# A change to a kernel

A Trainium2 kernel in raw Bass. Each change is traced through the code before it is run; then its result is given, and at the end why.

## The inputs

From the reference program:

~~~python
D_MODEL = 1024
BATCH = 1
SEQ = 512
DEPTH = 2
RMS_EPS = 1e-6
SSD_D_INNER = D_MODEL
SSD_HEAD_DIM = 64
SSD_HEADS = SSD_D_INNER // SSD_HEAD_DIM
SSD_GROUPS = 2
SSD_HEADS_PER_GROUP = SSD_HEADS // SSD_GROUPS
SSD_STATE = 128
SSD_CONV = 4
SSD_CONV_DIM = SSD_D_INNER + 2 * SSD_GROUPS * SSD_STATE
SSD_CHUNK = 128
SSD_NORM_EPS = 1e-5
RET_HEADS = 4
RET_QK_DIM = D_MODEL // 2
RET_V_DIM = D_MODEL
RET_QK_HEAD = RET_QK_DIM // RET_HEADS
RET_V_HEAD = RET_V_DIM // RET_HEADS
RET_CHUNK = 128
ROPE_BASE = 10000.0
IN_WIDTHS = (SSD_D_INNER, SSD_CONV_DIM, SSD_HEADS, RET_QK_DIM, RET_QK_DIM, RET_V_DIM, RET_V_DIM)
IN_PROJ_DIM = SSD_D_INNER + SSD_CONV_DIM + SSD_HEADS + 2 * RET_QK_DIM + 2 * RET_V_DIM
MIX_WIDTH = SSD_D_INNER + RET_V_DIM
RWKV_HEAD = 64
RWKV_HEADS = D_MODEL // RWKV_HEAD
RWKV_DECAY_LORA = 64
RWKV_A_LORA = 64
RWKV_GATE_LORA = 160
RWKV_LN_EPS = 64e-5
MOE_GROUPS = 4
MOE_EXPERTS_PER_GROUP = 4
MOE_EXPERTS = MOE_GROUPS * MOE_EXPERTS_PER_GROUP
~~~

The reference program's inputs, by name, type and shape:

~~~text
x: float32 [1, 512, 1024]
norm_mix_w: float32 [2, 1024]
norm_ffn_w: float32 [2, 1024]
norm_final_w: float32 [1024]
w_in_e: float32 [1, 1024, 5648]
ssd_conv_w: float32 [1, 4, 1536]
ssd_conv_b: float32 [1, 1536]
ssd_dt_bias: float32 [1, 16]
ssd_a_log: float32 [1, 16]
ssd_d: float32 [1, 16]
ssd_norm_w: float32 [1, 1024]
w_out_e: float32 [1, 2048, 1024]
rw_mu: float32 [1, 6, 1024]
rw_wr: float32 [1, 1024, 1024]
rw_wk: float32 [1, 1024, 1024]
rw_wv: float32 [1, 1024, 1024]
rw_wo: float32 [1, 1024, 1024]
rw_w0: float32 [1, 1024]
rw_w1: float32 [1, 1024, 64]
rw_w2: float32 [1, 64, 1024]
rw_a0: float32 [1, 1024]
rw_a1: float32 [1, 1024, 64]
rw_a2: float32 [1, 64, 1024]
rw_g1: float32 [1, 1024, 160]
rw_g2: float32 [1, 160, 1024]
rw_kk: float32 [1, 1024]
rw_ka: float32 [1, 1024]
rw_rk: float32 [1, 16, 64]
rw_lnx_w: float32 [1, 1024]
rw_lnx_b: float32 [1, 1024]
moe_wg: float32 [2, 1024, 4]
moe_bg: float32 [2, 4]
moe_we: float32 [2, 1024, 16]
moe_be: float32 [2, 16]
moe_w1: float32 [2, 16, 1024, 512]
moe_w3: float32 [2, 16, 1024, 512]
moe_w2: float32 [2, 16, 512, 1024]
~~~

## The kernel

This version passes the check below. Parts that the changes do not touch are left out, as marked.

~~~python
from contextlib import ExitStack
import concourse.bass as bass
import numpy as np
from concourse import mybir
ALU = mybir.AluOpType
ACT = mybir.ActivationFunctionType
F32 = mybir.dt.float32
I32 = mybir.dt.int32
U32 = mybir.dt.uint32
AX = mybir.AxisListType
P = 128
SEQ, D = 512, 1024
NT = SEQ // P
KD = D // P
HALF = 512
# ... lines 16 to 22 left out
W_HEADS, W_HD, W_LORA, G_LORA = 16, 64, 64, 160
# ... lines 24 to 58 left out
    before = (i[:, None] < i[None, :])
# ... lines 60 to 74 left out
    half = R_QK // 2
# ... lines 76 to 99 left out
    def __init__(self, engine, sem):
        self.engine, self.sem, self.n = engine, sem, 0
# ... lines 102 to 110 left out
    def wait(self, n=None):
        self.engine.wait_ge(self.sem, self.n if n is None else n)
    def link(self, ins):
        self.add(ins)
        self.wait()
class Trunk:
    def __init__(self, nc):
        self.nc, self.phase_semaphores = nc, []
    def semaphore(self, name):
        self.phase_semaphores.append(self.nc.alloc_semaphore(name))
        return self.phase_semaphores[-1]
    def recycle_semaphores(self):
        self.nc.clear_and_free_semaphores(self.phase_semaphores)
        self.nc.all_engine_barrier()
        self.phase_semaphores = []
def wide(ap, *shape):
    return ap.to_broadcast(list(shape))
class Norm:
    def __init__(self, t, tag, w_col, xn, ut, ms, banks, used=(None,) * NT):
        self.t, self.w_col, self.xn, self.ut, self.ms, self.banks, self.used = t, w_col, xn, ut, ms, banks, used
        self.s_ms, self.s_root, self.s_inv = (t.semaphore(f"{tag}_{n}") for n in ("ms", "root", "inverse"))
        self.s_xn, self.s_tr, self.s_ev = (t.semaphore(f"{tag}_{n}") for n in ("xn", "transposed", "evacuated"))
# ... lines 133 to 136 left out
    def root(self, act, m):
        act.wait_ge(self.s_ms, m + 1)
        self.t.nc.scalar.activation(self.ms[:, m:m + 1], self.ms[:, m:m + 1], ACT.Sqrt, bias=self.t.eps[:, 0:1]).then_inc(self.s_root, 1)
    def squares(self, act, m, ready):
        act.wait_ge(ready, 2 * m + 2)
        self.t.nc.scalar.activation(self.xn[:, m, :], self.t.h[:, m, :], ACT.Square, accum_out=self.ms[:, m:m + 1]).then_inc(self.s_ms, 1)
# ... lines 143 to 148 left out
    def scale(self, act, m):
        act.wait_ge(self.s_inv, m + 1)
        self.t.nc.scalar.activation(self.xn[:, m, :], self.t.h[:, m, :], ACT.Copy, scale=self.ms[:, m:m + 1]).then_inc(self.s_xn, 1)
# ... lines 152 to 156 left out
    def transposes(self, pe, m):
        t = self.t
        pe.wait_ge(self.s_xn, m + 1)
        if self.used[m] is not None:
            pe.wait_ge(self.s_ev, 2 * (self.used[m] + 1))
        for k in range(KD):
            mm = t.nc.tensor.transpose(t.bank[self.banks[m][k // 4]][:, (k % 4) * P:(k % 4 + 1) * P], self.xn[:, m, k * P:(k + 1) * P], t.ident)
            if k % 4 == 3:
                mm.then_inc(self.s_tr, 1)
    def evacuate(self, dve, m):
        for b in range(2):
            dve.wait_ge(self.s_tr, 2 * m + b + 1)
            self.t.nc.vector.tensor_tensor(self.ut[:, 4 * b:4 * b + 4, m * P:(m + 1) * P],
                                           self.t.bank[self.banks[m][b]][:, :].rearrange("p (k n) -> p k n", k=4),
                                           wide(self.w_col[:, 4 * b:4 * b + 4].unsqueeze(2), P, 4, P), ALU.mult).then_inc(self.s_ev, 1)
class Combine:
    def __init__(self, t, layer, y):
        self.t, self.y = t, y
        self.s_y = [t.semaphore(f"combine{layer}_row{i}") for i in range(2 * NT)]
        self.s_add = t.semaphore(f"combine{layer}_added")
# ... lines 177 to 192 left out
def norm_phase(t, tag, w_col, xn, ut, loading=False, combine=None):
    nc = t.nc
    with ExitStack() as c:
        ms = c.enter_context(nc.sbuf_tensor(f"{tag}_ms", [P, NT], F32))
        norm = Norm(t, tag, w_col, xn, ut, ms, [(2 * m, 2 * m + 1) for m in range(NT)])
        rows = Combine(t, *combine) if combine else None
        block = c.enter_context(nc.Block())
        if combine:
            @block.gpsimd
            def _(pool):
                rows.gathers(pool)
# ... lines 204 to 220 left out
        def _(act):
            for m in range(NT):
                if combine:
                    norm.squares(act, m, rows.s_add)
                    norm.root_of_sum(act, m)
                else:
                    norm.root(act, m)
                if m:
                    norm.scale(act, m - 1)
            norm.scale(act, NT - 1)
        @block.tensor
        def _(pe):
            if loading:
                pe.wait_ge(t.s_const, 2 * 16)
            for m in range(NT):
                norm.transposes(pe, m)
# ... lines 237 to 239 left out
        block = c.enter_context(nc.Block())
        @block.sync
        def _(sp):
            for m in range(NT):
                sp.dma_start(t.h[:, m, :], a["x"][0, m * P:(m + 1) * P, :]).then_inc(t.s_x[m], 16)
            for n in range(2):
                _, c0, width = IN_CHUNKS[n]
                sp.dma_start(t.ring[n % 2][:, :, 0:width], a["w_in_e"][0].rearrange("(k p) n -> p k n", p=P)[:, :, c0:c0 + width]
                             ).then_inc(t.s_win[n % 2], 16)
        @block.scalar
        def _(act):
            act.dma_start(t.common[:, :], a["common"]).then_inc(t.s_const, 16)
            act.dma_start(t.cols[:, :], a["cols"]).then_inc(t.s_const, 16)
            act.dma_start(t.l0c[:, :], a["layer0"]).then_inc(t.s_more, 16)
            act.dma_start(t.rows[:, :], wide(a["rows"], P, N_ROWS)).then_inc(t.s_more, 16)
            act.dma_start(t.router[:, :, :, :], a["router"]).then_inc(t.s_more, 16)
        @block.vector
        def _(dve):
            nc.vector.memset(t.zero[:, :], 0.0)
            for i, eps in enumerate((RMS_EPS, 1e-5, LN_EPS)):
                nc.vector.memset(t.eps[:, i:i + 1], eps)
def in_proj_phase(t, a, ut, xbc, xc, z, g, v, q, k, dt, bt, qr, kr, qt, kt, kd, tmp, a_dt, nacum, cum, ecum, ea):
# ... lines 262 to 266 left out
    parts = tmp[:, 0].rearrange("p m h d -> p (m h d)")[:, 0:SEQ]
    quarters = P // ROUTER_ROWS
    turns = [("B", i) for i in range(S_GROUPS * NT // 4)] + [(name, h) for name in ("qr", "kr") for h in range(R_HEADS)]
    steps, end = [], []
    for n, (kind, _, _) in enumerate(IN_CHUNKS):
# ... lines 272 to 280 left out
    with ExitStack() as c:
        s_parts = t.semaphore("in_dt_parts")
        s_pe = t.semaphore("in_group")
        s_ev = t.semaphore("in_evacuated")
        s_pad = t.semaphore("in_pad")
        s_dve = t.semaphore("in_dve")
# ... lines 287 to 292 left out
        s_sum = t.semaphore("in_sum")
        s_cum = t.semaphore("in_cum")
        block = c.enter_context(nc.Block())
        @block.sync
        def _(sp):
            for n in range(2, len(IN_CHUNKS)):
                sp.wait_ge(s_pe, end[n - 2])
                _, c0, width = IN_CHUNKS[n]
                sp.dma_start(t.ring[n % 2][:, :, 0:width], win[:, :, c0:c0 + width]).then_inc(t.s_win[n % 2], 16)
# ... lines 302 to 383 left out
        def _(pool):
            for b in range(XG_TILES):
                if b % 4 == 0:
                    pool.wait_ge(s_pe, 4 + 6 * (b // 4))
                pool.dma_start(t.xg[b * P:(b + 1) * P, :], t.zero[:, :]).then_inc(t.s_clear, 16)
# ... lines 389 to 457 left out
        block = c.enter_context(nc.Block())
        @block.tensor
        def _(pe):
            for n, (m, b) in enumerate(todo):
                for j in range(4):
                    mm = nc.tensor.transpose(t.bank[n][:, j * P:(j + 1) * P], xc[:, 4 * b + j, m * P:(m + 1) * P], t.ident)
                mm.then_inc(s_tr, 1)
        @block.scalar
        def _(act):
            for n, (m, b) in enumerate(todo):
                if b == 0:
                    act.wait_ge(s_tr, n + 1)
                    nc.scalar.activation(xs[:, m, 0:HALF], t.bank[n][:, :], ACT.Copy)
        @block.vector
        def _(dve):
            for n, (m, b) in enumerate(todo):
                if b:
                    dve.wait_ge(s_tr, n + 1)
                    nc.vector.tensor_copy(xs[:, m, HALF:D], t.bank[n][:, :])
def retention_phase(t, qt, kt, kd, v, g, s, state, yraw, y):
    nc = t.nc
    gamma = [1.0 - 2.0 ** (-5.0 - h) for h in range(R_HEADS)]
    with ExitStack() as c:
        s_qk = t.semaphore("ret_scores")
        s_msk = t.semaphore("ret_masked")
        s_y = t.semaphore("ret_y")
        s_up = t.semaphore("ret_update")
        s_st = t.semaphore("ret_state")
        s_raw = t.semaphore("ret_raw")
        s_ms = t.semaphore("ret_ms")
        s_rs = t.semaphore("ret_rs")
        ss = c.enter_context(nc.sbuf_tensor("ret_ss", [P, NT, R_HEADS], F32))
        block = c.enter_context(nc.Block())
# ... lines 491 to 521 left out
        def _(act):
            for m in range(NT):
                act.wait_ge(s_y, m + 1)
                for h in range(R_HEADS):
                    o = t.bank[2 + 2 * (m % 2) + h // 2][:, (h % 2) * R_V:(h % 2 + 1) * R_V]
                    nc.scalar.activation(yraw[:, m, h * R_V:(h + 1) * R_V], o, ACT.Copy,
                                         scale=t.l0c[:, L0_QDEC + h:L0_QDEC + h + 1]).then_inc(s_raw, 1)
            act.wait_ge(s_ms, NT * R_HEADS)
            nc.scalar.activation(ss[:, :, :], ss[:, :, :], ACT.Sqrt, bias=t.eps[:, 0:1]).then_inc(s_rs, 1)
        @block.vector
        def _(dve):
            table = t.l0c[:, L0_RET:L0_RET + R_HEADS * P].rearrange("p (h n) -> p h n", h=R_HEADS)
            def squares(m):
                dve.wait_ge(s_raw, R_HEADS * (m + 1))
                for h in range(R_HEADS):
                    hs = slice(h * R_V, (h + 1) * R_V)
                    nc.vector.tensor_tensor_reduce(y[:, m, hs], yraw[:, m, hs], yraw[:, m, hs], 1.0 / R_V, 0.0, ALU.mult, ALU.add,
                                                   ss[:, m, h:h + 1]).then_inc(s_ms, 1)
            def norm(m):
# ... lines 541 to 572 left out
def ssd_phase(t, xc, xs, bt, z, dt, a_dt, nacum, ecum, e, xdt, xde, state, decayed, y1, y, next_weights):
    nc = t.nc
    steps = [(m, gr) for m in range(NT) for gr in range(S_GROUPS)]
    w = S_HPG * S_HD
    nh = NT * S_HEADS
    with ExitStack() as c:
        s_seg = t.semaphore("ssd_segments")
        s_e = t.semaphore("ssd_decays")
# ... lines 581 to 584 left out
        s_y = t.semaphore("ssd_y")
        s_h = t.semaphore("ssd_state")
        s_t = t.semaphore("ssd_y_read")
        s_dve = t.semaphore("ssd_dve")
        s_pool = t.semaphore("ssd_pool")
        s_skip = t.semaphore("ssd_skip")
        s_ms = t.semaphore("ssd_ms")
        s_rs = t.semaphore("ssd_rs")
        ss = c.enter_context(nc.sbuf_tensor("ssd_ss", [P, len(steps)], F32))
        block = c.enter_context(nc.Block())
        @block.sync
        def _(sp):
            for n in range(2):
                sp.dma_start(t.ring[n], next_weights[n]).then_inc(t.s_wout[n], 16)
# ... lines 599 to 639 left out
        def _(act):
            for u, (m, gr) in enumerate(steps):
# ... lines 642 to 644 left out
                for h in range(S_HPG):
                    col = m * S_HEADS + gr * S_HPG + h
                    nc.scalar.activation(e[:, u % 2, h, :], t.bank[h // 4][:, (h % 4) * P:(h % 4 + 1) * P], ACT.Exp,
                                         bias=nacum[:, col:col + 1]).then_inc(s_e, 1)
# ... lines 649 to 720 left out
def proj_phase(t, tag, srcs, scales, mt, chunks, ring, w_sem, ffn_layer):
    nc = t.nc
    n_half = len(srcs)
    with ExitStack() as c:
        s_tr = t.semaphore(f"{tag}_transposed")
        s_ev = t.semaphore(f"{tag}_evacuated")
        s_pe = t.semaphore(f"{tag}_group")
        s_add = t.semaphore(f"{tag}_added")
        s_use = t.semaphore(f"{tag}_chunk_used")
        norm = ffn_norm(t, c, ffn_layer, [(2 * (m % 2), 2 * (m % 2) + 1) for m in range(NT)], (None, None, 0, 1))
        block = c.enter_context(nc.Block())
        banks = n_half * KD
        @block.sync
        def _(sp):
            for n in range(2, len(chunks)):
                half, part = divmod(n - 2, n_half)
                if part == n_half - 1:
                    sp.wait_ge(s_pe, NT * (half + 1))
                else:
                    sp.wait_ge(s_use, half + 1)
                sp.dma_start(ring[n % 2], chunks[n]).then_inc(w_sem[n % 2], 16)
            norm.store(sp, ffn_layer)
        @block.tensor
        def _(pe):
# ... lines 745 to 751 left out
            for n in range(len(chunks)):
                half, part = divmod(n, n_half)
# ... lines 754 to 767 left out
        def _(act):
            for n in range(0, banks):
                act.wait_ge(s_tr, n + 1)
                sc = scales[n // KD]
                nc.scalar.activation(mt[:, n, :], t.bank[n % 8][:, :], ACT.Copy,
                                     scale=1.0 if sc is None else sc[:, n % KD:n % KD + 1]).then_inc(s_ev, 1)
# ... lines 774 to 793 left out
    chain.link(nc.vector.scalar_tensor_tensor(out=cand, in0=cand, scalar=-32.0, in1=wide(iota.unsqueeze(1), *shape),
                                              op0=ALU.mult, op1=ALU.add))
    chain.link(nc.vector.tensor_reduce(least, cand, AX.X, ALU.min))
    chain.link(nc.vector.tensor_tensor(onehot, cand, wide(least.unsqueeze(2), *shape), ALU.is_equal))
def ffn_norm(t, c, layer, banks, used):
    A = views(t, AT_FFN, [("ut", (KD, SEQ)), ("xn", (NT, D))])
    ms = c.enter_context(t.nc.sbuf_tensor(f"ffn{layer}_ms", [P, NT], F32))
    return Norm(t, f"ffn{layer}", t.col(f"ffn{layer}"), A["xn"], A["ut"], ms, banks, used)
def moe(t, a, layer):
# ... lines 803 to 814 left out
    with ExitStack() as c:
        sem = lambda n: t.semaphore(f"moe{layer}_{n}")
# ... lines 817 to 824 left out
        s_half, s_y, s_ye, s_st = sem("w2_used"), sem("y"), sem("y_evacuated"), sem("y_stored")
# ... lines 826 to 839 left out
        parts = sb("parts", [P, SEQ])
# ... lines 841 to 845 left out
        pairs, begun = sb("pair_of", [P, TABLE]), sb("begun", [P, TABLE])
# ... lines 847 to 850 left out
        block = c.enter_context(nc.Block())
        rows = t.xg[0:2 * REGION, :].rearrange("(a r) (h n) -> h a r n", a=2, h=2)
        halves = t.xrows.rearrange("r (h n) -> (r h) n", h=2)
        before, ones = t.common[:, C_BEFORE:C_BEFORE + P], t.common[:, C_ONES:C_ONES + P]
# ... lines 855 to 1145 left out
def rwkv_proj_phase(t, a, ut, xj, sg, lora, weights, sigma, ag, r, k, v, g, kkn, sq, root, tmp, keep, u):
    nc = t.nc
    DOWN, UP, R0, G1, K0_, V0_, G2 = 0, 1, 17, 25, 27, 35, 43
    order = (1, 4, 0, 5, 2, 3)
# ... lines 1150 to 1155 left out
    low, top = slice(0, W_LORA), slice(W_LORA, P)
# ... lines 1157 to 1160 left out
    with ExitStack() as c:
        sem = lambda n: t.semaphore(f"rw_{n}")
        s_w = [sem(f"weights{i}") for i in range(2)]
        s_lora, s_gate = sem("lora_loaded"), sem("gate_loaded")
        s_scaled, s_tanh = sem("mix_scaled"), sem("tanh")
        s_xj, s_pe, s_ev, s_one, s_dve = sem("mix"), sem("group"), sem("evacuated"), sem("one_minus_mu"), sem("proj_dve")
        s_sq, s_sum, s_max, s_root, s_inv = (sem(n) for n in ("key_squares", "key_sums", "key_floored", "key_roots", "key_inverse"))
# ... lines 1168 to 1170 left out
        block = c.enter_context(nc.Block())
# ... lines 1172 to 1188 left out
        def _(pe):
# ... lines 1190 to 1202 left out
            def bonus(b):
                pe.wait_ge(s_rk, b + 1)
                for m in range(NT):
                    mm = nc.tensor.matmul(t.bank[BONUS][:, m * W_HEADS + 2 * b:m * W_HEADS + 2 * b + 2], tmp["x"][:, b % 3, m * P:(m + 1) * P],
                                          t.common[:, C_HALF:C_HALF + 2], start=True, stop=True)
                mm.then_inc(s_bon, 1)
# ... lines 1209 to 1264 left out
        def _(act):
            def evacuate(i, dst, func, rows=P, bias=0.0):
                act.wait_ge(s_pe, i + 1)
                kw = {} if func is ACT.Copy else {"bias": bias}
                nc.scalar.activation(dst, t.bank[i % BANKS][0:rows, :], func, **kw).then_inc(s_ev, 1)
# ... lines 1270 to 1329 left out
        def _(dve):
# ... lines 1331 to 1341 left out
            def sums():
                for b in range(KD):
                    dve.wait_ge(s_ev, UP + 2 * b + 1)
                    for m in range(NT):
                        part = sigma[:, b, m * P:(m + 1) * P]
# ... lines 1347 to 1352 left out
                nc.vector.tensor_scalar(keep["up"], flat(keep["mid"]), LOG_DECAY, None, ALU.mult).then_inc(s_d, 1)
                nc.vector.tensor_scalar(keep["down"], flat(keep["mid"]), -LOG_DECAY, None, ALU.mult).then_inc(s_d, 1)
# ... lines 1355 to 1375 left out
            def key_inverse(b):
                dve.wait_ge(s_sum, b + 1)
                nc.vector.tensor_scalar(root, t.bank[SUM][:, :], 1e-24, None, ALU.max).then_inc(s_max, 1)
                dve.wait_ge(s_root, b + 1)
                nc.vector.reciprocal(root, root).then_inc(s_inv, 1)
# ... lines 1381 to 1384 left out
            def products(b):
# ... lines 1386 to 1404 left out
            nc.vector.tensor_copy(keep["bonus"], t.bank[BONUS][:, 0:NT * W_HEADS])
# ... lines 1406 to 1412 left out
        def _(pool):
            ch = Chain(pool, s_pool)
            for b in range(KD):
# ... lines 1416 to 1421 left out
                nc.gpsimd.tensor_tensor(ag[:, b, :], ag[:, b, :], pinv, ALU.mult).then_inc(s_out, 1)
B32 = 32
class Diagonal:
    def __init__(self, t, tag, u):
        self.t, self.u = t, u
        self.s_product, self.s_evacuated = t.semaphore(f"{tag}_diagonal"), t.semaphore(f"{tag}_diagonal_evacuated")
        self.s_step, self.s_solved = t.semaphore(f"{tag}_elimination"), t.semaphore(f"{tag}_solved")
        self.turned, self.solved = (u[n].rearrange("p (c n) -> p c n", c=B32) for n in ("turned", "solved"))
    def products(self, sigma, ag, batch, banks):
# ... lines 1431 to 1441 left out
    def evacuate(self, act, banks):
        act.wait_ge(self.s_product, 1)
        for rr in range(2):
            self.t.nc.scalar.activation(self.u["diag"][:, rr * HALF:(rr + 1) * HALF], self.t.bank[banks[rr]][:, :], ACT.Copy).then_inc(self.s_evacuated, 1)
    def begin(self, dve):
        nc = self.t.nc
        ch = self.chain = Chain(dve, self.s_step)
# ... lines 1449 to 1452 left out
    def eliminate(self, c0):
        nc, ch = self.t.nc, self.chain
        n, w = B32 - 1 - c0, c0 + 1
        part = self.u["diag"][:, 0:n * w].rearrange("p (i c) -> p i c", i=n)
        ch.link(nc.vector.tensor_tensor(part, wide(self.turned[:, c0, w:B32].unsqueeze(2), P, n, w),
                                        wide(self.solved[:, c0, 0:w].unsqueeze(1), P, n, w), ALU.mult))
        ch.link(nc.vector.tensor_tensor(self.solved[:, w:B32, 0:w], self.solved[:, w:B32, 0:w], part, ALU.add))
    def finish(self, batch):
# ... lines 1461 to 1467 stand in the diff
    BLOCKS = P // B
    LOWER, UPPER, OUT, UPDATE, RHS = 3, 4, 1, 2, 0
    DIAG = (1, 2)
    ROWS = (0, 5, 6, 7)
    KINDS = (("ak", k, sigma, C_BEFORE), ("rb", ag, r, C_UPTO), ("rk", k, r, C_UPTO))
    AK, RB, RK = range(3)
    todo = [(src, dst, m, j) for src, dst in ((ag, btok), (k, ktok)) for m in range(NT) for j in range(2)]
    four = lambda ap: ap.rearrange("p (h n) -> p h n", h=4)
    eight = lambda ap: ap.rearrange("p (h n) -> p h n", h=8)
    head = lambda j, rr: slice((2 * j + rr) * W_HD, (2 * j + rr + 1) * W_HD)
    pair = lambda b: slice(b * P, (b + 1) * P)
    half = lambda rr: slice(64 * rr, 64 * rr + 64)
    quarter = lambda i: slice(B * i, B * i + B)
# ... lines 1481 to 1486 stand in the diff
        s_sc, s_sc_e, s_rhs, s_rhs_e, s_sa, s_sa_e = (sem(n) for n in ("scores", "scores_masked", "rhs", "rhs_evacuated", "sa", "sa_evacuated"))
        s_up, s_up_e, s_y, s_y_e, s_st = (sem(n) for n in ("update", "update_added", "y", "y_evacuated", "state"))
        block = c.enter_context(nc.Block())
        mask = lambda col: wide(t.common[:, col:col + P].unsqueeze(1), P, 4, P)
        tt, tl, lt = [eight(x) for x in u["tt"]], eight(u["t"]), eight(u["lt"])
        inv, inv_t = ([x.rearrange("p (h n) -> p h n", n=B) for x in u[n]] for n in ("inv", "inv_t"))
        def of_step(it):
            m, p = steps[it]
            return m // 2, [(rr, j, rr * 4 + j, rr * W_HEADS + (m % 2) * KD + 4 * p + j) for rr in range(2) for j in range(4)]
        def inverses(table, it, rows):
            m, p = steps[it]
            at = (m % 2) * KD + 4 * p
# ... lines 1499 to 1504 stand in the diff
                for n in range(first, end):
                    src, _, m, j = todo[n]
                    if n >= len(ROWS):
                        pe.wait_ge(s_rows_e, n - len(ROWS) + 1)
# ... lines 1509 to 1511 left out
            def scores(it, kind):
# ... lines 1513 to 1522 left out
                mm.then_inc(s_sc, 1)
# ... lines 1524 to 1534 left out
            def x32(it):
                batch, heads = of_step(it)
# ... lines 1537 to 1544 left out
            def m32(it):
                batch, heads = of_step(it)
# ... lines 1547 to 1556 left out
            def x64(it):
                pe.wait_ge(s_m5_e, 3 * it + 3)
                pe.wait_ge(s_set, 6 * it + 2)
                for h in range(8):
                    mm = nc.tensor.matmul(t.bank[LOWER][half(1), h * 64:(h + 1) * 64], lt[half(0), h, B:B + 64], tl[half(0), h, :], start=True, stop=True)
                mm.then_inc(s_x6, 1)
            def m64(it):
                pe.wait_ge(s_x6_e, it + 1)
                pe.wait_ge(s_set, 6 * it + 6)
# ... lines 1566 to 1596 left out
            def update_of_sa(it):
# ... lines 1598 to 1600 left out
                mm.then_inc(s_up, 1)
            def y_of_v(it):
                m, p = steps[it]
                pe.wait_ge(s_sc_e, 6 * it + 6)
                if it:
                    pe.wait_ge(s_y_e, it)
# ... lines 1607 to 1613 left out
            def y_of_sa(it):
# ... lines 1615 to 1618 left out
                mm.then_inc(s_y, 1)
# ... lines 1620 to 1655 left out
        def _(act):
            def rows_evacuation(first, end):
                for n in range(first, end):
                    _, dst, m, j = todo[n]
                    act.wait_ge(s_rows, n + 1)
                    nc.scalar.activation(dst[:, m, j * HALF:(j + 1) * HALF], t.bank[ROWS[n % len(ROWS)]][:, :], ACT.Copy).then_inc(s_rows_e, 1)
# ... lines 1662 to 1676 left out
            def x64_evacuation(it):
                act.wait_ge(s_x6, it + 1)
# ... lines 1679 to 1688 left out
            second.evacuate(act, DIAG)
            for it, (m, p) in enumerate(steps):
                act.wait_ge(s_rhs, it + 1)
                nc.scalar.activation(u["rhs"], t.bank[RHS][:, :], ACT.Copy).then_inc(s_rhs_e, 1)
                act.wait_ge(s_m6, it + 1)
# ... lines 1694 to 1699 stand in the diff
                act.wait_ge(s_y, it + 1)
                nc.scalar.activation(btok[:, m, 4 * p * P:4 * (p + 1) * P], t.bank[OUT][:, :], ACT.Copy).then_inc(s_y_e, 1)
                if it + 1 < len(steps):
                    m32_evacuation(it + 1)
                    x64_evacuation(it + 1)
        @block.vector
        def _(dve):
            ch = Chain(dve, s_new)
            def masked(it, kind):
                name, _, _, col = KINDS[kind]
                f = 6 * it + 2 * kind
                dve.wait_ge(s_sc, 3 * it + kind + 1)
                for rr in range(2):
                    nc.vector.tensor_tensor(four(u[name][rr]), four(t.bank[5 + (f + rr) % 3][:, :]), mask(col), ALU.mult).then_inc(s_sc_e, 1)
            def new_state(it):
                m, p = steps[it]
                dve.wait_ge(s_up, it + 1)
                part = [(half(rr), slice(4 * p, 4 * p + 4), head(0, rr)) for rr in range(2)]
                for rows, bs, cols in part:
# ... lines 1719 to 1721 left out
                    else:
                        ch.add(nc.vector.tensor_copy(state[rows, bs, cols], new))
                ch.wait()
                dve.sem_inc(s_up_e, 1)
                for rows, bs, cols in part:
                    nc.vector.tensor_tensor(state[rows, bs, cols], state[rows, bs, cols], wide(keep["factor"][rows, bs, m:m + 1], 64, 4, W_HD),
                                            ALU.mult).then_inc(s_st, 1)
            todo_c = iter(range(B - 1))
# ... lines 1730 to 1746 stand in the diff
                    masked(it + 1, AK)
                if it < 2:
                    some(6)
# ... lines 1750 to 1755 stand in the diff
                nc.gpsimd.memset(x, 0.0).then_inc(s_zero, 1)
            pool.wait_ge(s_zero, 3)
            for it, (m, p) in enumerate(steps):
                if m >= 2:
                    pool.wait_ge(second.s_solved, 2)
                if it:
                    pool.wait_ge(s_x6, it)
                for i in range(2):
                    nc.gpsimd.tensor_copy(by_half(tl[quarter(i), :, i * B:(i + 1) * B]), inverses("inv", it, quarter(i))).then_inc(s_set, 1)
                if it >= 2:
# ... lines 1766 to 1813 stand in the diff
                for half in range(2):
                    if m == 0:
                        pe.wait_ge(s_w[half], 16)
                    for k_ in range(KD):
# ... lines 1818 to 1863 stand in the diff
                    hs = t.h[:, m, half * HALF:(half + 1) * HALF]
                    nc.vector.tensor_tensor(hs, hs, t.bank[4 + 2 * (m % 2) + half][:, :], ALU.add).then_inc(s_add, 1)
# ... lines 1866 to 1886 stand in the diff
    at_kkn = RING + 7 * KD * SEQ
    V = views(t, RING + KD * SEQ, [("v", (NT, D)), ("g", (NT, D))])
    xn = views(t, at_kkn, [("xn", (NT, D))])["xn"]
    weights = views(t, at_kkn, [("weights", (NT * D,))])["weights"]
    norm_phase(t, "mix1", t.col("mix1"), xn, M["ut"], combine=(0, views(t, 0, [("rows", (2 * NT, D))])["rows"]))
    keep = {"one_minus_mu": t.l0c[:, 0:6 * KD], "mid": t.l0c[:, 64:64 + KD * NT].rearrange("p (b m) -> p b m", b=KD),
# ... lines 1893 to 1897 left out
    low = views(t, RING, [("tt0", (D,)), ("tt1", (D,)), ("t", (HALF,)), ("inv0", (D,)), ("sa", (HALF,))])
    high = views(t, at_kkn, [("diag", (D,)), ("turned", (D,)), ("solved", (D,)), ("inv_t0", (D,))]
                 + [(f"{n}{rr}", (HALF,)) for n in ("ak", "rb", "rk") for rr in range(2)] + [("lt", (8 * 96,))])
    u = {"tt": [low["tt0"], low["tt1"]], "t": low["t"], "sa": low["sa"], "rhs": t.l0c[:, HALF:2 * HALF], "lt": high["lt"],
         "diag": high["diag"], "turned": high["turned"], "solved": high["solved"],
         "inv": [low["inv0"], high["diag"]], "inv_t": [high["inv_t0"], high["turned"]]}
    u.update({n: [high[f"{n}{rr}"] for rr in range(2)] for n in ("ak", "rb", "rk")})
# ... lines 1905 to 1915 stand in the diff
        sem = lambda n: t.semaphore(f"final_{n}")
        s_w, s_ms, s_root, s_inv, s_y, s_out = (sem(n) for n in ("weight", "ms", "root", "inverse", "y", "out"))
        ms = c.enter_context(nc.sbuf_tensor("final_ms", [P, NT], F32))
        combine = Combine(t, DEPTH - 1, rows)
        block = c.enter_context(nc.Block())
        @block.sync
        def _(sp):
            sp.dma_start(w, wide(a["final_w"], P, D)).then_inc(s_w, 16)
            for m in range(NT):
                sp.wait_ge(s_y, m + 1)
                sp.dma_start(out[0, m * P:(m + 1) * P, :], y[:, m, :]).then_inc(s_out, 16)
            sp.wait_ge(s_out, 16 * NT)
        @block.gpsimd
        def _(pool):
            combine.gathers(pool)
        @block.scalar
        def _(act):
            for m in range(NT):
                act.wait_ge(combine.s_add, 2 * m + 2)
                nc.scalar.activation(y[:, m, :], t.h[:, m, :], ACT.Square, accum_out=ms[:, m:m + 1]).then_inc(s_ms, 1)
                act.wait_ge(s_ms, m + 1)
                nc.scalar.activation(ms[:, m:m + 1], ms[:, m:m + 1], ACT.Sqrt, bias=t.eps[:, 0:1], scale=1.0 / D).then_inc(s_root, 1)
        @block.vector
        def _(dve):
            def finish(m):
                dve.wait_ge(s_root, m + 1)
                nc.vector.reciprocal(ms[:, m:m + 1], ms[:, m:m + 1]).then_inc(s_inv, 1)
                dve.wait_ge(s_inv, m + 1)
                nc.vector.scalar_tensor_tensor(out=y[:, m, :], in0=t.h[:, m, :], scalar=ms[:, m:m + 1], in1=w, op0=ALU.mult,
                                               op1=ALU.mult).then_inc(s_y, 1)
            for m in range(NT):
                combine.add(dve, m)
                if m == 0:
                    dve.wait_ge(s_w, 16)
# ... lines 1950 to 1952 left out
def _(sp):
            sp.dma_start(out.rearrange("o (m p) d -> p (o m) d", p=P), t.h[:, :, :] if srcs is None else srcs).then_inc(s, 16)
            sp.wait_ge(s, 16)
INPUTS = {"x": (1, SEQ, D), "w_in_e": None, "w_out_e": None, "cols": (P, N_COLS), "rows": (1, N_ROWS), "common": (P, C_ALL),
          "layer0": (P, L0_ALL)}
def views(t, start, spec):
    out, at = {}, start
# ... lines 1960 to 1974 left out
RING = 2 * KD * HALF
def trunk(nc, a, out):
    with ExitStack() as c:
        t = Trunk(nc)
        sb = lambda name, shape, dt=F32: c.enter_context(nc.sbuf_tensor(name, shape, dt))
# ... lines 1980 to 1984 left out
        t.eps = sb("eps", [P, 3])
# ... lines 1986 to 1992 left out
        t.s_win = [c.enter_context(nc.semaphore(f"w_in_loaded{i}")) for i in range(2)]
        t.s_wout = [c.enter_context(nc.semaphore(f"w_out_loaded{i}")) for i in range(2)]
        t.s_rows = [c.enter_context(nc.semaphore(f"rows_stored{i}")) for i in range(DEPTH)]
        t.s_x = [c.enter_context(nc.semaphore(f"x_loaded{m}")) for m in range(NT)]
        t.s_const, t.s_more = c.enter_context(nc.semaphore("constants_loaded")), c.enter_context(nc.semaphore("more_constants_loaded"))
        t.s_clear = c.enter_context(nc.semaphore("slots_cleared"))
        t.xg, t.xrows = a["xg"], a["xrows"]
        ring = views(t, 0, [("r0", (KD, HALF)), ("r1", (KD, HALF))])
        t.ring = [ring["r0"], ring["r1"]]
        load_phase(t, a)
        at = RING
# ... lines 2004 to 2028 left out
        y1 = views(t, at_xbc, [("y1", (2, HALF))])["y1"]
        ys = A["v"]
        w = a["w_out_e"][0].rearrange("(j k p) n -> j p k n", p=P, k=KD)
        w_out = [w[j][:, :, n * HALF:(n + 1) * HALF] for n in range(2) for j in range(2)]
        ssd_phase(t, A["xc"], xs, A["bt"], A["z"], A["dt"], A["a_dt"], A["nacum"], A["ecum"], S1["e"], S1["xdt"], S1["xde"],
                  S2["state"], S2["decayed"], y1, ys, w_out)
# ... lines 2035 to 2041 stand in the diff
        final_phase(t, a, out, F["w"], F["rows"], F["y"])
def kernel(**inputs):
    import concourse.bacc as bacc
    from concourse.bass_utils import run_bass_kernel_spmd
# ... lines 2046 to 2070 left out
    gate = np.concatenate([f["rw_g1"][0][:, :P]] + [f["rw_g1"][0][:, P:]] * (P // (G_LORA - P)), 1)
# ... lines 2072 to 2084 left out
~~~

## The check

Each version is built for the chip and then run in the instruction-level simulator with its race detector on. The run must end, and the outputs must be finite and agree with the reference within bounds. A version can fail by a data race, a semaphore race, a deadlock, NaN or inf, wrong values, a read of memory that it has not written, or a refusal by the build. The simulator fills memory that was never written with NaN and refuses most reads of bytes that still belong to an earlier tile.

## Change 1, to the kernel above

~~~diff
--- before.py
+++ after.py
@@ -1461,7 +1461,58 @@
         nc, u = self.t.nc, self.u
         nc.vector.transpose(u["inv"][batch].rearrange("p (h c) -> p c h", c=B32), self.solved.rearrange("p i c -> p c i")).then_inc(self.s_solved, 1)
         nc.vector.transpose(u["inv_t"][batch].rearrange("p (h c) -> p c h", c=B32), self.solved).then_inc(self.s_solved, 1)
-def rwkv_scan_phase(t, sigma, ag, r, k, v, btok, ktok, u, state, keep):
+class HeadNorm:
+    def __init__(self, t, c, tag, y, v, g, lnw, lnb, sq, keep):
+        self.t, self.y, self.v, self.g, self.lnw, self.lnb, self.sq, self.keep = t, y, v, g, lnw, lnb, sq, keep
+        self.mean = c.enter_context(t.nc.sbuf_tensor(f"{tag}_mean", [P, NT, W_HEADS], F32))
+        self.var = c.enter_context(t.nc.sbuf_tensor(f"{tag}_var", [P, NT, W_HEADS], F32))
+        self.s_step, self.s_c, self.s_sq, self.s_var, self.s_rt, self.s_bv, self.s_y = (
+            t.semaphore(f"{tag}_{n}") for n in ("norm", "centred", "squares", "var", "root", "bonus_v", "y_done"))
+        self.n = 0
+        self.order = {}
+    def heads(self, ap):
+        return ap.rearrange("p (h n) -> p h n", h=W_HEADS)
+    def per_head(self, ap):
+        return wide(ap.unsqueeze(2), P, W_HEADS, W_HD)
+    def begun(self, m):
+        return self.order.setdefault(m, len(self.order))
+    def start(self, dve):
+        self.dve, self.ch = dve, Chain(dve, self.s_step)
+    def sums(self, m):
+        self.ch.link(self.t.nc.vector.tensor_reduce(self.mean[:, m, :], self.heads(self.y[:, m, :]), AX.X, ALU.add))
+    def centre(self, m):
+        nc = self.t.nc
+        self.ch.link(nc.vector.tensor_scalar(self.mean[:, m, :], self.mean[:, m, :], 1.0 / W_HD, None, ALU.mult))
+        nc.vector.tensor_tensor(self.heads(self.y[:, m, :]), self.heads(self.y[:, m, :]), self.per_head(self.mean[:, m, :]), ALU.subtract).then_inc(self.s_c, 1)
+    def variance(self, m):
+        self.dve.wait_ge(self.s_sq, self.begun(m) + 1)
+        self.t.nc.vector.tensor_reduce(self.var[:, m, :], self.heads(self.sq), AX.X, ALU.add).then_inc(self.s_var, 1)
+    def deviation(self, act, m):
+        act.wait_ge(self.s_var, self.begun(m) + 1)
+        self.t.nc.scalar.activation(self.var[:, m, :], self.var[:, m, :], ACT.Sqrt, bias=self.t.eps[:, 2:3], scale=1.0 / W_HD).then_inc(self.s_rt, 1)
+    def scale(self, m):
+        nc = self.t.nc
+        self.dve.wait_ge(self.s_rt, self.begun(m) + 1)
+        self.ch.link(nc.vector.reciprocal(self.var[:, m, :], self.var[:, m, :]))
+        self.ch.link(nc.vector.tensor_tensor(self.heads(self.y[:, m, :]), self.heads(self.y[:, m, :]), self.per_head(self.var[:, m, :]), ALU.mult))
+    def weigh(self, m):
+        self.ch.link(self.t.nc.vector.tensor_tensor(self.y[:, m, :], self.y[:, m, :], self.lnw, ALU.mult))
+    def shift(self, m):
+        self.ch.link(self.t.nc.vector.tensor_tensor(self.y[:, m, :], self.y[:, m, :], self.lnb, ALU.add))
+    def bonus(self, m):
+        self.dve.wait_ge(self.s_bv, self.begun(m) + 1)
+        self.ch.link(self.t.nc.vector.tensor_tensor(self.y[:, m, :], self.y[:, m, :], self.v[:, m, :], ALU.add))
+    def gate(self, m):
+        self.t.nc.vector.tensor_tensor(self.y[:, m, :], self.y[:, m, :], self.g[:, m, :], ALU.mult).then_inc(self.s_y, 1)
+    def squares(self, pool, m):
+        nc, n = self.t.nc, self.begun(m)
+        pool.wait_ge(self.s_c, n + 1)
+        if n:
+            pool.wait_ge(self.s_var, n)
+        nc.gpsimd.tensor_tensor(self.sq, self.y[:, m, :], self.y[:, m, :], ALU.mult).then_inc(self.s_sq, 1)
+        bonus = self.keep["bonus"][:, m * W_HEADS:(m + 1) * W_HEADS]
+        nc.gpsimd.tensor_tensor(self.heads(self.v[:, m, :]), self.heads(self.v[:, m, :]), self.per_head(bonus), ALU.mult).then_inc(self.s_bv, 1)
+def rwkv_scan_phase(t, a, sigma, ag, r, k, v, g, btok, ktok, u, state, keep, wo_ring, s_w):
     nc = t.nc
     steps = [(m, p) for m in range(NT) for p in range(2)]
     B = B32
@@ -1481,6 +1532,8 @@
     with ExitStack() as c:
         sem = lambda n: t.semaphore(f"scan_{n}")
         second = Diagonal(t, "scan", u)
+        normed = HeadNorm(t, c, "scan", btok, v, g, u["lnw"], u["lnb"], u["sq"], keep)
+        s_ln = sem("norm_weights")
         s_rows, s_rows_e, s_zero, s_set, s_new = sem("rows_turned"), sem("rows_evacuated"), sem("zeroed"), sem("diagonal_set"), sem("state_added")
         s_lt, s_lt_e, s_x5, s_x5_e, s_m5, s_m5_e = (sem(n) for n in ("lower", "lower_evacuated", "x32", "x32_evacuated", "m32", "m32_evacuated"))
         s_x6, s_x6_e, s_m6, s_m6_e = (sem(n) for n in ("x64", "x64_evacuated", "m64", "m64_evacuated"))
@@ -1499,6 +1552,17 @@
             return u[table][m // 2][rows, :].rearrange("p (r h n) -> p r h n", r=2, n=B)[:, :, at:at + 4, :]
         def by_half(ap):
             return ap.rearrange("p (r h) n -> p r h n", r=2)
+        @block.sync
+        def _(sp):
+            wo = a["rw_wo"][0].rearrange("(k p) n -> p k n", p=P)
+            sp.wait_ge(s_x6, 4)
+            sp.wait_ge(s_set, 24)
+            for i, name in enumerate(("lnw", "lnb")):
+                sp.dma_start(u[name], wide(a["lnx"][i:i + 1, :], P, D)).then_inc(s_ln, 16)
+            sp.wait_ge(s_up, 2 * (NT - 1))
+            sp.dma_start(wo_ring[0], wo[:, :, 0:HALF]).then_inc(s_w[0], 16)
+            sp.wait_ge(s_sc, 3 * len(steps) - 1)
+            sp.dma_start(wo_ring[1], wo[:, :, HALF:D]).then_inc(s_w[1], 16)
         @block.tensor
         def _(pe):
             def rows(first, end):
@@ -1694,6 +1758,11 @@
                 nc.scalar.activation(tt[it % 2][half(0), :, 64:P], eight(t.bank[UPPER][half(0), :]), ACT.Copy).then_inc(s_m6_e, 1)
                 act.wait_ge(s_sa, it + 1)
                 nc.scalar.activation(u["sa"], t.bank[RHS][:, :], ACT.Copy).then_inc(s_sa_e, 1)
+                if it == 5:
+                    normed.deviation(act, 0)
+                    normed.deviation(act, 1)
+                if it == 7:
+                    normed.deviation(act, 2)
                 if it + 1 < len(steps):
                     lower_evacuation(it + 1)
                     x32_evacuation(it + 1)
@@ -1730,17 +1799,33 @@
             def some(n):
                 for _, c0 in zip(range(n), todo_c):
                     second.eliminate(c0)
+            n = normed
+            early, middle, late = {}, {}, {}
+            early[4], middle[4], late[4] = [(n.sums, 0)], [(n.centre, 0), (n.sums, 1)], [(n.variance, 0), (n.centre, 1)]
+            early[5], middle[5], late[5] = [(n.variance, 1)], [(n.scale, 0), (n.weigh, 0), (n.shift, 0)], [(n.bonus, 0), (n.gate, 0), (n.scale, 1)]
+            early[6], middle[6], late[6] = [(n.weigh, 1)], [(n.shift, 1), (n.bonus, 1), (n.gate, 1)], [(n.sums, 2), (n.centre, 2)]
+            early[7], middle[7], late[7] = [(n.variance, 2)], [(n.scale, 2), (n.weigh, 2), (n.shift, 2)], [(n.bonus, 2), (n.gate, 2)]
+            def normalise(parts):
+                for part, m in parts:
+                    if part == n.sums:
+                        dve.wait_ge(s_y_e, 2 * m + 2)
+                    if part == n.weigh:
+                        dve.wait_ge(s_ln, 32)
+                    part(m)
+            normed.start(dve)
             masked(0, AK)
             for it, (m, p) in enumerate(steps):
                 masked(it, RB)
                 if it in (1, 2):
                     some(2)
+                normalise(early.get(it, ()))
                 masked(it, RK)
                 if it == 0:
                     second.begin(dve)
                     some(2)
                 if it in (1, 2):
                     some(5)
+                normalise(middle.get(it, ()))
                 if m + 1 < NT:
                     new_state(it)
                 if it + 1 < len(steps):
@@ -1750,6 +1835,7 @@
                 if it == 2:
                     some(B)
                     second.finish(1)
+                normalise(late.get(it, ()))
         @block.gpsimd
         def _(pool):
             for x in (u["t"], u["tt"][0], u["tt"][1]):
@@ -1766,48 +1852,40 @@
                     pool.wait_ge(s_sa, it - 1)
                 for i in range(BLOCKS):
                     nc.gpsimd.tensor_copy(by_half(tt[it % 2][quarter(i), :, i * B:(i + 1) * B]), inverses("inv_t", it, quarter(i))).then_inc(s_set, 1)
-def rwkv_out_phase(t, a, y, v, g, lnw, lnb, sq, mt, ring, keep):
+                if it == 5:
+                    pool.wait_ge(s_set, 6 * it + 6)
+                    normed.squares(pool, 0)
+                    normed.squares(pool, 1)
+                    pool.wait_ge(normed.s_bv, 2)
+            pool.wait_ge(s_set, 6 * len(steps))
+            normed.squares(pool, 2)
+def rwkv_out_phase(t, a, y, v, g, lnw, lnb, sq, mt, ring, s_w, keep):
     nc = t.nc
-    wo = a["rw_wo"][0].rearrange("(k p) n -> p k n", p=P)
+    LAST = NT - 1
     with ExitStack() as c:
         sem = lambda n: t.semaphore(f"out_{n}")
-        s_ln, s_dve, s_c, s_sq, s_var, s_rt, s_bv, s_y = (sem(n) for n in ("ln", "dve", "centred", "squares", "var", "root", "bonus_v", "y"))
-        s_w = [sem(f"weights{i}") for i in range(2)]
         s_tr, s_ev, s_pe, s_add = sem("transposed"), sem("evacuated"), sem("product"), sem("added")
-        mean = c.enter_context(nc.sbuf_tensor("out_mean", [P, NT, W_HEADS], F32))
-        var = c.enter_context(nc.sbuf_tensor("out_var", [P, NT, W_HEADS], F32))
+        normed = HeadNorm(t, c, "out", y, v, g, lnw, lnb, sq, keep)
         norm = ffn_norm(t, c, 1, [(4 + 2 * (m % 2), 5 + 2 * (m % 2)) for m in range(NT)], (None,) * NT)
         block = c.enter_context(nc.Block())
-        heads = lambda ap: ap.rearrange("p (h n) -> p h n", h=W_HEADS)
-        per_head = lambda ap: wide(ap.unsqueeze(2), P, W_HEADS, W_HD)
         @block.sync
         def _(sp):
-            sp.dma_start(lnw, wide(a["lnx"][0:1, :], P, D)).then_inc(s_ln, 16)
-            sp.dma_start(lnb, wide(a["lnx"][1:2, :], P, D)).then_inc(s_ln, 16)
-            for half in range(2):
-                sp.dma_start(ring[half], wo[:, :, half * HALF:(half + 1) * HALF]).then_inc(s_w[half], 16)
             norm.store(sp, 1)
         @block.gpsimd
         def _(pool):
-            for m in range(NT):
-                pool.wait_ge(s_c, m + 1)
-                if m:
-                    pool.wait_ge(s_var, m)
-                nc.gpsimd.tensor_tensor(sq, y[:, m, :], y[:, m, :], ALU.mult).then_inc(s_sq, 1)
-                bonus = keep["bonus"][:, m * W_HEADS:(m + 1) * W_HEADS]
-                nc.gpsimd.tensor_tensor(heads(v[:, m, :]), heads(v[:, m, :]), per_head(bonus), ALU.mult).then_inc(s_bv, 1)
+            normed.squares(pool, LAST)
         @block.tensor
         def _(pe):
             def transposes(m):
-                pe.wait_ge(s_y, m + 1)
+                if m == LAST:
+                    pe.wait_ge(normed.s_y, 1)
                 if m >= 2:
                     pe.wait_ge(s_ev, 2 * (m - 1))
                 for i in range(2):
                     for j in range(4):
                         mm = nc.tensor.transpose(t.bank[2 * (m % 2) + i][:, j * P:(j + 1) * P], y[:, m, (4 * i + j) * P:(4 * i + j + 1) * P], t.ident)
                     mm.then_inc(s_tr, 1)
-            for m in range(NT):
-                transposes(m)
+            def products(m):
                 pe.wait_ge(s_ev, 2 * (m + 1))
                 if m >= 2:
                     pe.wait_ge(norm.s_ev, 2 * (m - 1))
@@ -1818,46 +1896,36 @@
                         mm = nc.tensor.matmul(t.bank[4 + 2 * (m % 2) + half][:, :], mt[:, k_, m * P:(m + 1) * P], ring[half][:, k_, :],
                                               start=k_ == 0, stop=k_ == KD - 1)
                     mm.then_inc(s_pe, 1)
+            transposes(0)
+            transposes(1)
+            for m in range(NT):
+                products(m)
                 if m:
                     norm.transposes(pe, m - 1)
-            norm.transposes(pe, NT - 1)
+                if m + 2 < NT:
+                    transposes(m + 2)
+            norm.transposes(pe, LAST)
         @block.scalar
         def _(act):
-            def deviation(m):
-                act.wait_ge(s_var, m + 1)
-                nc.scalar.activation(var[:, m, :], var[:, m, :], ACT.Sqrt, bias=t.eps[:, 2:3], scale=1.0 / W_HD).then_inc(s_rt, 1)
-            deviation(0)
-            for m in range(NT):
-                if m + 1 < NT:
-                    deviation(m + 1)
+            def evacuate(m):
                 for i in range(2):
                     act.wait_ge(s_tr, 2 * m + i + 1)
                     nc.scalar.activation(mt[:, 4 * i:4 * i + 4, m * P:(m + 1) * P],
                                          t.bank[2 * (m % 2) + i][:, :].rearrange("p (k n) -> p k n", k=4), ACT.Copy).then_inc(s_ev, 1)
-                if m:
-                    norm.root(act, m - 1)
-                    norm.scale(act, m - 1)
-            norm.root(act, NT - 1)
-            norm.scale(act, NT - 1)
+            evacuate(0)
+            evacuate(1)
+            normed.deviation(act, LAST)
+            for m in range(NT):
+                if m + 2 < NT:
+                    if m:
+                        norm.root(act, m - 1)
+                        norm.scale(act, m - 1)
+                    evacuate(m + 2)
+            for m in range(NT - 3, NT):
+                norm.root(act, m)
+                norm.scale(act, m)
         @block.vector
         def _(dve):
-            ch = Chain(dve, s_dve)
-            def centre(m):
-                ch.link(nc.vector.tensor_reduce(mean[:, m, :], heads(y[:, m, :]), AX.X, ALU.add))
-                ch.link(nc.vector.tensor_scalar(mean[:, m, :], mean[:, m, :], 1.0 / W_HD, None, ALU.mult))
-                nc.vector.tensor_tensor(heads(y[:, m, :]), heads(y[:, m, :]), per_head(mean[:, m, :]), ALU.subtract).then_inc(s_c, 1)
-            def variance(m):
-                dve.wait_ge(s_sq, m + 1)
-                nc.vector.tensor_reduce(var[:, m, :], heads(sq), AX.X, ALU.add).then_inc(s_var, 1)
-            def finish(m):
-                dve.wait_ge(s_rt, m + 1)
-                ch.link(nc.vector.reciprocal(var[:, m, :], var[:, m, :]))
-                ch.link(nc.vector.tensor_tensor(heads(y[:, m, :]), heads(y[:, m, :]), per_head(var[:, m, :]), ALU.mult))
-                ch.link(nc.vector.tensor_tensor(y[:, m, :], y[:, m, :], lnw, ALU.mult))
-                ch.link(nc.vector.tensor_tensor(y[:, m, :], y[:, m, :], lnb, ALU.add))
-                dve.wait_ge(s_bv, m + 1)
-                ch.link(nc.vector.tensor_tensor(y[:, m, :], y[:, m, :], v[:, m, :], ALU.add))
-                nc.vector.tensor_tensor(y[:, m, :], y[:, m, :], g[:, m, :], ALU.mult).then_inc(s_y, 1)
             def residual(m):
                 for half in range(2):
                     dve.wait_ge(s_pe, 2 * m + half + 1)
@@ -1866,21 +1934,14 @@
                 dve.wait_ge(s_add, 2 * m + 2)
                 norm.mean_square(dve, m)
                 norm.inverse(dve, m)
-            centre(0)
-            variance(0)
-            dve.wait_ge(s_ln, 32)
+            normed.start(dve)
+            for part in (normed.sums, normed.centre, normed.variance, normed.scale, normed.weigh, normed.shift, normed.bonus, normed.gate):
+                part(LAST)
             for m in range(NT):
-                finish(m)
-                if m + 1 < NT:
-                    centre(m + 1)
-                    variance(m + 1)
-                if m >= 2:
-                    norm.evacuate(dve, m - 2)
+                residual(m)
                 if m:
-                    residual(m - 1)
-            norm.evacuate(dve, NT - 2)
-            residual(NT - 1)
-            norm.evacuate(dve, NT - 1)
+                    norm.evacuate(dve, m - 1)
+            norm.evacuate(dve, LAST)
 def rwkv(t, a):
     M = views(t, RING, [("ut", (KD, SEQ)), ("mix0", (KD, SEQ)), ("mix1", (KD, SEQ)), ("sigma", (KD, SEQ)), ("ag", (KD, SEQ)), ("r", (KD, SEQ)),
                         ("k", (KD, SEQ)), ("kkn", (KD, SEQ)), ("sg", (2, SEQ)), ("lora", (SEQ,)), ("k2", (2, SEQ)), ("root", (SEQ,)), ("sq", (SEQ,))])
@@ -1905,11 +1966,13 @@
     rwkv_proj_phase(t, a, M["ut"], [M["mix0"], M["mix1"]], M["sg"], M["lora"], weights, M["sigma"], M["ag"], M["r"], M["k"], V["v"], V["g"],
                     M["kkn"], [M["lora"], M["sq"]], M["root"], T, keep, u)
     btok, ktok = (t.ring[i].rearrange("p k n -> p (k n)").rearrange("p (m n) -> p m n", m=NT) for i in range(2))
+    t.recycle_semaphores()
     state = t.zero.rearrange("p (b n) -> p b n", b=KD)
-    rwkv_scan_phase(t, M["sigma"], M["ag"], M["r"], M["k"], V["v"], btok, ktok, u, state, keep)
-    E = views(t, RING, [("lnw", (D,)), ("lnb", (D,)), ("sq", (D,))])
-    O = views(t, RING + 3 * KD * SEQ, [("ring0", (KD, HALF)), ("ring1", (KD, HALF)), ("mt", (KD, SEQ))])
-    rwkv_out_phase(t, a, btok, V["v"], V["g"], E["lnw"], E["lnb"], E["sq"], O["mt"], [O["ring0"], O["ring1"]], keep)
+    u.update({"lnw": low["inv0"], "lnb": high["inv_t0"], "sq": high["solved"]})
+    s_w = [t.semaphore(f"wo_loaded{i}") for i in range(2)]
+    wo_ring = [t.ring[1], M["ag"]]
+    rwkv_scan_phase(t, a, M["sigma"], M["ag"], M["r"], M["k"], V["v"], V["g"], btok, ktok, u, state, keep, wo_ring, s_w)
+    rwkv_out_phase(t, a, btok, V["v"], V["g"], u["lnw"], u["lnb"], u["sq"], M["r"], wo_ring, s_w, keep)
 def final_phase(t, a, out, w, rows, y):
     nc = t.nc
     with ExitStack() as c:
@@ -2035,7 +2098,6 @@
         mt = views(t, at_z, [("mt", (2 * KD, SEQ))])["mt"]
         proj_phase(t, "wout", [ys, yr], [t.col("ssdn"), None], mt, w_out, t.ring, t.s_wout, 0)
         moe(t, a, 0)
-        t.recycle_semaphores()
         rwkv(t, a)
         moe(t, a, 1)
         F = views(t, 0, [("w", (D,)), ("rows", (2 * NT, D)), ("y", (NT, D))])
~~~

### Trace

1. Hunks in order.
- New class `HeadNorm`: per-head mean, variance, scale, weights, bonus and gate over `y`. It allocates `mean` and `var` ([P, 4, 16] fp32, 256 bytes each) and seven semaphores; `begun(m)` numbers row tiles by first call.
- Scan `ExitStack`: creates `normed` on `btok` and adds `s_ln`.
- Scan SP queue: loads `lnw`, `lnb`, `wo_ring[0]`, `wo_ring[1]` mid-scan.
- Scan ACT: `deviation` at it 5 and 7.
- Scan DVE: tables `early`, `middle`, `late` for tiles 0 to 2.
- Scan Pool: `squares(0)`, `squares(1)` at it 5, `squares(2)` after the loop.
- `rwkv_out_phase`: only tile 3 is normalised there; the load block goes and PE, ACT and DVE are reordered.
- `rwkv`: new aliases, `s_w`, and `recycle_semaphores` moved between projection and scan.
- `trunk`: the old recycle is removed.

2. Numbering. In the scan, the scalar body is declared before the DVE and Pool bodies and calls `deviation(act, 0)`, `1`, `2`, so `order` is {0:0, 1:1, 2:2}. DVE and Pool use the same order. In the out phase a new object meets only `LAST`, which gets 0, so its waits are for 1. The counts match.

3. Can the `lnw`/`lnb` loads hit live bytes? `lnw` is `low["inv0"]` and `lnb` is `high["inv_t0"]`, the tables of batch 0, its 0 to 3. Pool reads them in copies that increment `s_set` 2 + 4 = 6 times per trip, so `sp.wait_ge(s_set, 24)` covers trips 0 to 3. PE may read them in `x32` and `m32`, bodies left out. `x64` waits `s_m5_e` at `3 * it + 3`, so it follows the evacuated products of its own trip. `s_x6 >= 4` means `x64(3)` is done, and the Trainium skill's TensorE page says matmuls start and complete in program order. Batch 1 uses `high["diag"]` and `high["turned"]`. Closed as far as printed.

4. `sq` is `high["solved"]`. The elimination last reads it in `finish(1)` at it 2, which increments `s_solved` twice. Pool waits `second.s_solved, 2` from m = 2 on, before its first `squares` at it 5.

5. `wo_ring[0]` is `t.ring[1]`, the bytes of `ktok`. Updates feed `new_state` only for `m + 1 < NT`, its 0 to 5, and `sp.wait_ge(s_up, 6)` is met by the last of them. `y` is written to `btok`, which is `ring[0]`. The ACT evacuations into `ktok` belong to the `rows` transposes; where PE places them is left out, though `s_rows_e` gates them.

6. `wo_ring[1]` is `M["ag"]`. `masked` waits `3 * it + kind + 1`, so AK, RB, RK of it 7 are counts 22, 23, 24. `KINDS` has RB reading `ag`; RK reads `k` and `r`. A wait for 23 covers the last score read. The body of `lower` is left out; ACT evacuates lower(7) in trip 6, before the y of trip 6.

7. `v` is scaled in place by Pool while the scan still runs. Tile 0: `squares(0)` needs `s_c >= 1`. Its centre follows `sums(0)`, which waited `s_y_e >= 2`, so the y of its 0 and 1 is out; DVE also passed `new_state(1)`. Tile 1: `s_c >= 2` follows `s_y_e >= 4` and `new_state(3)`. Tile 2: `s_c >= 3` comes in `late[6]`, after `s_y_e >= 6` and `new_state(5)`, which waited `s_up >= 6`. PE still needs only tile 3. The rewritten rows are dead to it.

8. Deadlock around trips 4 and 5. DVE in `late[4]` blocks in `variance(0)` for `s_sq >= 1`. Pool gives it after its trip 5 copies, which need `s_x6 >= 5` and `s_sa >= 4`; both belong to trips 4 and 3. DVE has already done `masked(5, AK)`. Then `centre(1)` makes `s_c = 2`, and `squares(1)` finds `s_var >= 1`. `early[5]` takes `s_sq >= 2`.
ACT at it 5, after the sa copy, waits `s_var >= 1` and `>= 2`. The second follows `masked(5, RB)`, which needs PE's RB score of trip 5. Would PE put that score behind work needing a later ACT evacuation, such as x32(6)? The PE loop, lines 1620 to 1655, is left out. RB(5)'s bank reuse needs only `masked(5, AK)`, already done. No printed line forms the cycle.
`middle[5]` waits `s_rt >= 1`, from ACT after sa(5). That does not need `masked(6, AK)`: `new_state(5)` already stood before that mask and needed the update from sa(5).

9. Last trips. `late[6]`: `sums(2)` waits `s_y_e >= 6`, then `s_c = 3`. `early[7]`: `variance(2)` waits `s_sq >= 3`. Pool reaches it after trip 7, with `s_x6 >= 7`, `s_sa >= 6`, `s_set >= 48`, none from DVE's trip 7. ACT `deviation(2)` at it 7 then gives `s_rt = 3`, and `middle[7]` proceeds. `bonus(2)` waits `s_bv >= 3`. No cycle.

10. Same-engine hazards on DVE. The skill says a DVE read after write needs a semaphore. `sums`, the mean scaling, `weigh`, `shift` and `bonus` are linked. The subtraction's result reaches `scale` through `s_c`, `s_sq`, `s_var`, `s_rt`. Pool's read of `y` ends before `scale` overwrites it by that same chain. `sq` is reused only after `pool.wait_ge(self.s_var, n)`. `weigh` waits `s_ln` 32, the full count of both DMAs. New operands are SBUF, so Pool touches no PSUM.

11. Out phase. PE order is T0 T1 P0 T2 P1 N0 T3 P2 N1 P3 N2 N3. ACT: evacuate 0, 1, deviation(3), evacuate 2, root and scale 0, evacuate 3, then 1 to 3. DVE does tile 3, then residual(0), residual(1), evacuate(0), and so on. residual(1) needs root(1), which follows evacuate(3), hence T3, which needs N0 and `normed.s_y >= 1`; both are available. P2 waits `norm.s_ev >= 2`, given after residual(1). P3 waits 4, given after residual(2). Banks 4 and 5 return to P2 only after that evacuation. T2 and T3 wait for their older evacuations through `s_ev`. PE waits `s_w[half]` 16 at m = 0, so the removed loads' waits survive.

12. Could `AT_FFN` overlap the new places? `mt` is still `RING + 5 * KD * SEQ`, the old place (3 plus two rings), and `ring1` is still `ag`. `t.ring` was already streaming in `proj_phase` beside the same norm buffers. `lnb` and `sq` move into the kkn region; if `xn` lies there, DVE's tile 3 work precedes `residual(0)`, and its linked steps wait for the reads of `sq` and `lnb`, so those reads are complete first.

13. Recycling. `s_w` is allocated after the clear, and no projection semaphore is handed to the scan. The first period gains the mix1 and projection semaphores, roughly forty, while the second loses them. The semaphore total cannot be summed exactly because moe's list is partly left out; the visible names leave room. `mean` and `var` add 512 bytes to the scan, which the out phase already held.

14. Weighing: no fault follows from the printed lines. The riskiest new access is the DMA into `M["ag"]`, closed by `sp.wait_ge(s_sc, 3 * len(steps) - 1)`. The remaining doubt is the unseen PE order, which could yield a deadlock at ACT's trip 5 or a race on `ag`. A pass is the likelier result.

Verdict before the run: it passes the check (chance of passing: 79 in 100).

### Result

The version passed the check. It also gave the right result on a Trainium2 chip.

## Why change 1 passed

A near version failed with a data race:

~~~text
RaceCondition: Serialization hazard (Pool instruction with Q7 core 0 reading SBUF partitions 32-47 then Pool instruction with Q7 core 2 reading SBUF partitions 32-47): the earlier instruction is Pool instruction #159 and engine Pool is only synchronized with Pool instructions through #155 when the current instruction issues; two Q7 cores both reading, or both writing, the same 16 SBUF partitions at the same time can corrupt data and hang the Pool engine (seen on trn2 hardware). Make the Pool engine wait for the earlier instruction's completion before it issues the current one.
Earlier instruction:
[cut]
~~~

From that version to this one:

~~~diff
--- before.py
+++ after.py
@@ -1854,6 +1854,9 @@
                     nc.gpsimd.tensor_copy(by_half(tt[it % 2][quarter(i), :, i * B:(i + 1) * B]), inverses("inv_t", it, quarter(i))).then_inc(s_set, 1)
                 if it == 5:
+                    pool.wait_ge(s_set, 6 * it + 6)
                     normed.squares(pool, 0)
                     normed.squares(pool, 1)
+                    pool.wait_ge(normed.s_bv, 2)
+            pool.wait_ge(s_set, 6 * len(steps))
             normed.squares(pool, 2)
 def rwkv_out_phase(t, a, y, v, g, lnw, lnb, sq, mt, ring, s_w, keep):
~~~

The riskiest place is Pool's mix of operand widths. The copies in trips 0 to 7 act on `quarter(i)`, 32 partitions starting at `B * i`, while `squares` covers all 128. Q7 cores are counted from the operand's start, so `quarter(1)` puts core 0 on partitions 32-47, and a full-width instruction puts core 2 there.

The message supplies the deciding rule: two cores both reading, or both writing, the same 16 partitions must be separated by a completion wait. The Trainium skill's GPSIMD page adds that consecutive Pool instructions are no barrier between cores.

`pool.wait_ge(s_set, 6 * it + 6)` at trip 5 waits for 36, every copy so far. `pool.wait_ge(normed.s_bv, 2)` covers the reverse order before trip 6's copies. `pool.wait_ge(s_set, 6 * len(steps))` waits for 48 before `squares(2)`.

The near version lacked all three. Its message has core 0 earlier and core 2 later, which is copy then square: likely a `quarter(1)` copy and `squares(0)`, though the instructions are cut off. Removing each wait alone was not run.

Before the change the full-width squares sat in `rwkv_out_phase`, in a separate block after the scan's copies.

The trace in hindsight. The forecast was right. The real risk was not examined: step 9 lists `s_set >= 48` only as a possible deadlock, and step 10 treats same-engine hazards on DVE alone, so Pool against Pool was never traced. The pass rested on steps 3 to 11, which closed lifetimes and cycles.

Steps 3, 5, 6 and 8 rested on left-out PE bodies or order, step 12 on the unseen `AT_FFN`, and step 13 on an uncounted semaphore total.

The pass settles the doubts about a deadlock at ACT's trip 5, a race on `ag` and semaphore room, for this build and run; the chip also gave the right result.

To carry over. When full-partition Pool work is moved among Pool instructions on operands starting at other partitions, map each Q7 core from the operand's start and check for a completion wait in both directions, even where both only read.
